# A change to a kernel

A Trainium2 kernel in Tile. Each change is traced through the code before it is run; then its result is given, and at the end why.

## The inputs

From the reference program:

~~~python
D_MODEL = 2048
BATCH = 1
SEQ = 256
DEPTH = 1
D_MIX = D_MODEL
W_ATTN = D_MIX // 4
W_CONV = D_MIX // 4
W_HGRN = D_MIX // 4
W_RET = D_MIX - W_ATTN - W_CONV - W_HGRN
HEAD_DIM = 64
N_ATTN_HEADS = W_ATTN // HEAD_DIM
N_KV_HEADS = 2
WINDOW = 128
ATTN_BLOCK = 128
CONV_WIDTH = 3
HGRN_HEADS = 4
HGRN_DK = W_HGRN // HGRN_HEADS
HGRN_DV = W_HGRN // HGRN_HEADS
HGRN_CHUNK = 64
RET_HEADS = 4
RET_DK = W_RET // RET_HEADS
RET_DV = W_RET // RET_HEADS
RET_CHUNK = 128
N_EXPERTS = 16
N_GROUPS = 4
EXPERTS_PER_GROUP = N_EXPERTS // N_GROUPS
TOP_K = 2
D_EXPERT = 1024
DEEPNORM_ALPHA = (2.0 * DEPTH) ** 0.25
DEEPNORM_BETA = (8.0 * DEPTH) ** -0.25
LN_EPS = 1e-5
HEAD_NORM_EPS = 1e-6
D_IN_PROJ = sum(SPLIT_SIZES)
SPLIT_POINTS = tuple(sum(SPLIT_SIZES[:i + 1]) for i in range(len(SPLIT_SIZES) - 1))
kernel_name = "hybrid_parallel_groups_deepnorm_grouped_moe"
_drawn_inputs = setup_inputs
def setup_inputs(seed: int = 0) -> dict:
    key = jax.random.key(seed)
    ks = jax.random.split(key, 21)
    f32 = jnp.float32
    def nrm(k, shape, scale):
        return jax.random.normal(k, shape, f32) * scale
    gamma0 = 1.0 - 2.0 ** (-5.0 - np.arange(RET_HEADS, dtype=np.float32))
    ret_logit0 = jnp.asarray(np.log(gamma0) - np.log1p(-gamma0), dtype=f32)
    return {
        "x": nrm(ks[0], (BATCH, SEQ, D_MODEL), 1.0),
        "emb_ln_g": 1.0 + nrm(ks[1], (D_MODEL,), 0.02),
        "emb_ln_b": nrm(ks[2], (D_MODEL,), 0.02),
        "w_in": nrm(ks[3], (DEPTH, D_MODEL, D_IN_PROJ), D_MODEL ** -0.5),
        "attn_sink": nrm(ks[4], (DEPTH, N_ATTN_HEADS), 0.5),
        "conv_w": nrm(ks[5], (DEPTH, CONV_WIDTH, W_CONV), CONV_WIDTH ** -0.5),
        "hgrn_lb": nrm(ks[6], (DEPTH, HGRN_HEADS * HGRN_DK), 1.0),
        "hgrn_norm_g": 1.0 + nrm(ks[7], (DEPTH, W_HGRN), 0.02),
        "ret_decay_logit": ret_logit0[None, None, :] + nrm(ks[8], (DEPTH, 2, RET_HEADS), 0.01),
        "ret_norm_g": 1.0 + nrm(ks[9], (DEPTH, W_RET), 0.02),
        "w_out": nrm(ks[10], (DEPTH, D_MIX, D_MODEL), D_MIX ** -0.5 * DEEPNORM_BETA),
        "ln1_g": 1.0 + nrm(ks[11], (DEPTH, D_MODEL), 0.02),
        "ln1_b": nrm(ks[12], (DEPTH, D_MODEL), 0.02),
        "router_w": nrm(ks[13], (D_MODEL, N_EXPERTS), D_MODEL ** -0.5),
        "router_b": nrm(ks[14], (N_EXPERTS,), 0.01),
        "w_gate": nrm(ks[15], (DEPTH, N_EXPERTS, D_MODEL, D_EXPERT), D_MODEL ** -0.5),
        "w_up": nrm(ks[16], (DEPTH, N_EXPERTS, D_MODEL, D_EXPERT), D_MODEL ** -0.5),
        "w_down": nrm(ks[17], (DEPTH, N_EXPERTS, D_EXPERT, D_MODEL), D_EXPERT ** -0.5 * DEEPNORM_BETA),
        "ln2_g": 1.0 + nrm(ks[18], (DEPTH, D_MODEL), 0.02),
        "ln2_b": nrm(ks[19], (DEPTH, D_MODEL), 0.02),
    }
def setup_inputs(seed=0):
    import zlib
    import numpy as np
    out = dict(_drawn_inputs(seed))
    spreads = {}
    factors = {'attn_sink': 92.786,
     'hgrn_norm_g': 23.752,
     'ret_norm_g': 30.106,
     'ln2_g': 22.852,
     'ln2_b': 23.417,
     'router_b': 4.002}
    for name, (base, spread) in spreads.items():
        noise = np.random.default_rng([zlib.crc32(name.encode()), seed]).standard_normal(out[name].shape)
        drawn = base * np.exp(spread * noise) if base else spread * noise
        out[name] = __import__('jax').numpy.asarray(drawn.astype(out[name].dtype))
    for name, factor in factors.items():
        out[name] = (out[name] * factor).astype(out[name].dtype)
    return out
~~~

## The kernel

This version passes the check below. Parts that the changes do not touch are left out, as marked.

~~~python
import math
from contextlib import ExitStack
import concourse.bass as bass
import concourse.tile as tile
from concourse import mybir
from concourse._compat import with_exitstack
from concourse.masks import make_identity
F32 = mybir.dt.float32
F32R = mybir.dt.float32r
BF16 = mybir.dt.bfloat16
I8 = mybir.dt.int8
AF = mybir.ActivationFunctionType
ALU = mybir.AluOpType
AX = mybir.AxisListType
PSUM = bass.MemoryType.PSUM
P = 128
S = 256
D = 2048
KD = D // P
NT = S // P
HEADS = 4
A_HEADS = 8
NE = 16
NG = 4
EG = 4
FE = 1024
CAP = 64
OVF_AT = 4
N_RING_0 = 3
N_RING_A = 11
N_RING_B = 2
N_RING = N_RING_0 + N_RING_A + N_RING_B
WINDOW = 128
LN_EPS = 1e-5
HN_EPS = 1e-6
ALPHA = 2.0 ** 0.25
_SPLIT = dict(a_q=512, a_k=128, a_v=128, c_b=512, c_c=512, c_h=512, g_q=512, g_zf=512, g_zb=512,
              g_i=512, g_o=512, r_q=512, r_k=512, r_v=512, r_g=512)
COL = {}
_o = 0
for _n, _w in _SPLIT.items():
    COL[_n] = _o
    _o += _w
Y_ATTN, Y_CONV, Y_HGRN, Y_RET = 0, 4, 8, 12
WARM = (12, 12, 3, 3, 22)
AHEAD = (3, 6, 9, 11, 14, 16, 19, 21, 24, 27, 29)
GATHER = {0: ((0, 2), (2, 2)), 2: ((4, 4),), 4: ((8, 4),), 6: ((12, 4),)}
def view(ap, offset, dims):
    return bass.AP(tensor=ap.tensor, offset=ap.offset + offset,
                   ap=[list(ap.ap[0])] + [list(d) for d in dims])
@with_exitstack
def encoder_kernel(ctx, tc, x, emb_ln_g, emb_ln_b, w_in, attn_sink, conv_w, hgrn_lb, hgrn_norm_g,
                   ret_decay_logit, ret_norm_g, w_out, ln1_g, ln1_b, router_w, router_b,
                   w_gate, w_up, w_down, ln2_g, ln2_b, out):
    nc = tc.nc
    V, A, G, T = nc.vector, nc.scalar, nc.gpsimd, nc.tensor
    const = ctx.enter_context(tc.tile_pool(name="const", bufs=1, side="left"))
    stat = ctx.enter_context(tc.tile_pool(name="stat", bufs=4, side="left"))
    acc_pool = ctx.enter_context(tc.tile_pool(name="ps_acc", bufs=4, space=PSUM))
    mix_ps = ctx.enter_context(tc.tile_pool(name="ps_mix", bufs=4, space=PSUM))
    def bank(name):
        return mix_ps.tile([P, 512], F32, name=name, tag="mix")
    def abank(name):
        return acc_pool.tile([P, 512], F32, name=name, tag="acc")
    w_cm = tc.tile_pool(name="wstage", bufs=1, side="left")
    wp = w_cm.__enter__()
    y_cm = tc.tile_pool(name="ypool", bufs=1, side="left")
    yp = y_cm.__enter__()
    ring_0 = ctx.enter_context(tc.tile_pool(name="ring_0", bufs=1, side="right",
                                             reuse_waits="tile"))
    m_cm = tc.tile_pool(name="mixing", bufs=1, side="right")
    mp = m_cm.__enter__()
    order = tc.manual_schedule(engines={mybir.EngineType.PE, mybir.EngineType.Pool,
                                        mybir.EngineType.SP})
    order.__enter__()
    rings = [(ring_0, N_RING_0)]
    n_ring = [0]
    spare = []
    fetched = []
    def wtile(name):
        if n_ring[0] == N_RING and spare:
            return spare.pop(0)
        i = n_ring[0] % N_RING
        n_ring[0] += 1
        for pool, n in rings:
            if i < n:
                return pool.tile([P, 2048], F32, name=name, tag="w", bufs=n)
            i -= n
    def load_gate_up(e, k0, wi):
        wt = wtile(f"w{wi}_{e}_{k0}").rearrange("p (k f) -> p k f", k=2)
        nc.sync.dma_start(wt, (w_gate, w_up)[wi][0, e, k0 * P:(k0 + 2) * P, :]
                          .rearrange("(k p) f -> p k f", p=P))
        return wt
    def fetch(n):
        for _ in range(n):
            i = len(fetched)
            fetched.append(load_gate_up(0, i // 2 * 2, i % 2))
    x_sb = const.tile([P, NT, D], F32, name="x_sb")
    for t in range(NT):
        for c in range(2):
            nc.sync.dma_start(x_sb[:, t, c * 1024:(c + 1) * 1024],
                              x[0, t * P:(t + 1) * P, c * 1024:(c + 1) * 1024])
    ident = const.tile([P, P], F32, name="ident")
    make_identity(nc, ident)
    half = const.tile([P, 2 * HEADS], F32, name="half")
    G.memset(half[:], -0.5)
    rows_e = mp.tile([32, P], F32, name="rows_e")
    for i, src in enumerate((emb_ln_g, emb_ln_b)):
        A.dma_start(rows_e[16 * i:16 * i + 16, :], src.rearrange("(k p) -> k p", p=P))
    def wdma(src, k0, c0, n, name):
        raw = wp.tile([P, 2, 512], F32, name=f"raw_{name}", tag="raw", bufs=4)
        nc.sync.dma_start(raw[:, :, :n], src[k0 * P:(k0 + 2) * P, c0:c0 + n]
                          .rearrange("(k p) c -> p k c", p=P))
        return raw
    raws = [wdma(w_in[0], k0, COL["g_zf"], 512, f"g_zf{k0}") for k0 in range(0, 8, 2)]
    NROW = 16 * 4 + 12 + 4 * 3
    rows = const.tile([NROW, P], F32, name="rows")
    R_1G, R_1B, R_2G, R_2B, R_CW, R_HG, R_RG, R_LB = 0, 16, 32, 48, 64, 76, 80, 84
    for r0, n, src in ((R_LB, 4, hgrn_lb[0]), (R_1G, 16, ln1_g[0]), (R_1B, 16, ln1_b[0]),
                       (R_2G, 16, ln2_g[0]), (R_2B, 16, ln2_b[0]), (R_HG, 4, hgrn_norm_g[0]),
                       (R_RG, 4, ret_norm_g[0])):
        nc.sync.dma_start(rows[r0:r0 + n, :], src.rearrange("(k p) -> k p", p=P))
    nc.sync.dma_start(rows[R_CW:R_CW + 12, :], conv_w[0].rearrange("w (k p) -> (w k) p", p=P))
    dl_bc = const.tile([P, 8], F32, name="dl_bc")
    nc.sync.dma_start(dl_bc[:], ret_decay_logit.rearrange("o a h -> o (a h)").broadcast_to([P, 8]))
    sink_bc = const.tile([P, A_HEADS], F32, name="sink_bc")
    nc.sync.dma_start(sink_bc[:], attn_sink.broadcast_to([P, A_HEADS]))
    rb_bc = const.tile([P, NE], F32, name="rb_bc")
    nc.sync.dma_start(rb_bc[:], router_b.rearrange("(o e) -> o e", o=1).broadcast_to([P, NE]))
    rw_sb = const.tile([P, KD, NE], F32, name="rw_sb")
    nc.sync.dma_start(rw_sb[:], router_w.rearrange("(k p) e -> p k e", p=P))
    def blk(name):
        return mp.tile([P, 1024], F32, name=name, tag="blk", bufs=10)
    def rstd_of(dst, var, eps):
        n = var.shape[-1]
        G.tensor_scalar(dst, var, float(eps), None, op0=ALU.add)
        G.tensor_tensor(out=dst, in0=dst, in1=half[:, :n], op=ALU.pow)
    def affine(i, dst, src, scale, shift):
        if i % 2:
            A.activation(dst, src, AF.Identity, bias=shift, scale=scale)
        else:
            V.tensor_scalar(dst, src, scale, shift, op0=ALU.mult, op1=ALU.add)
    masks = const.tile([P, 7, P], I8, name="masks")
    slot = const.tile([P, CAP], F32, name="slot")
    tri = const.tile([P, P], BF16, name="tri")
    ones_bf = const.tile([P, P], BF16, name="ones_bf")
    ones = const.tile([P, P], F32, name="ones")
    lower = const.tile([P, 4, 4], I8, name="lower")
    cols = const.tile([P, NROW], F32, name="cols")
    lbs = const.tile([P, 4, 4], F32, name="lbs")
    lg = const.tile([P, 8], F32, name="lg")
    dabs = mp.tile([P, 384], F32, name="dabs")
    rpos = mp.tile([P, 384], F32, name="rpos")
    rneg = mp.tile([P, 384], F32, name="rneg")
    def col(base, k):
        return cols[:, base + k:base + k + 1]
    zmask = mp.tile([P, P], I8, name="zmask")
    def level_masks(levels):
        for i in levels:
            m = 1 << i
            mk = masks[:, i, :].rearrange("p (n m) -> p n m", m=m)
            G.affine_select(out=mk, in_=zmask.rearrange("p (n m) -> p n m", m=m),
                            pattern=[[-m, P // m], [0, m]], compare_op=ALU.is_ge, fill=1.0,
                            base=0, channel_multiplier=1)
            G.affine_select(out=mk, in_=mk, pattern=[[m, P // m], [0, m]], compare_op=ALU.is_ge,
                            fill=1.0, base=m - 1, channel_multiplier=-1)
    def router_masks():
        G.iota(slot[:], pattern=[[1, CAP]], base=1, channel_multiplier=0,
               allow_small_or_imprecise_dtypes=True)
        G.memset(ones_bf[:], 1.0)
        G.affine_select(out=tri[:], in_=ones_bf[:], pattern=[[1, P]], compare_op=ALU.is_gt, fill=0.0,
                        base=0, channel_multiplier=-1)
        G.memset(ones[:], 1.0)
        G.affine_select(out=lower[:], in_=zmask[:, :16].rearrange("p (a b) -> p a b", a=4),
                        pattern=[[-1, 4], [1, 4]], compare_op=ALU.is_ge,
                        fill=1.0, base=0, channel_multiplier=0)
    def distances():
        rel = mp.tile([P, 384], F32, name="rel", tag="dec", bufs=2)
        G.iota(rel[:], pattern=[[1, 384]], base=-P, channel_multiplier=-1,
               allow_small_or_imprecise_dtypes=True)
        far = mp.tile([P, 384], F32, name="far", tag="dec", bufs=2)
        G.tensor_scalar(rpos[:], rel[:], 0.0, None, op0=ALU.max)
        G.tensor_scalar(rneg[:], rel[:], -1.0, 0.0, op0=ALU.mult, op1=ALU.max)
        G.tensor_add(dabs[:], rpos[:], rneg[:])
        G.tensor_scalar(far[:], dabs[:], float(WINDOW), 1e30, op0=ALU.is_gt, op1=ALU.mult)
        G.tensor_add(dabs[:], dabs[:], far[:])
    def keep_warm(n):
        pw = bank("pw")
        for _ in range(n):
            T.matmul(pw[:, :P], ident[:], ident[:], start=True, stop=True)
    start = tc.manual_schedule(engines={mybir.EngineType.DVE, mybir.EngineType.Activation})
    start.__enter__()
    cols_e = mp.tile([P, 32], F32, name="cols_e")
    hT_hi = mp.tile([P, KD, S], F32R, name="hT_hi")
    hT_lo = mp.tile([P, KD, S], F32R, name="hT_lo")
    st_e = stat.tile([P, NT, 4, 6], F32, name="st_e", bufs=1)
    mv_e = stat.tile([P, NT, 2], F32, name="mv_e", bufs=1)
    rs_e = stat.tile([P, NT], F32, name="rs_e", bufs=1)
    nmr_e = stat.tile([P, 1], F32, name="nmr_e", bufs=1)
    h32 = {}
    def x_part(t, c):
        return x_sb[:, t, c * 512:(c + 1) * 512]
    def x_stats(t, cs):
        for c in cs:
            V.bn_stats(out=st_e[:, t, c, :], in_=x_part(t, c))
    def x_mean(t):
        V.bn_aggr(out=mv_e[:, t, :], in_=st_e[:, t].rearrange("p a b -> p (a b)"))
        rstd_of(rs_e[:, t:t + 1], mv_e[:, t, 1:2], LN_EPS)
    def x_norm(t, c):
        sl = x_part(t, c)
        if t == 0:
            A.activation(sl, sl, AF.Identity, bias=nmr_e[:], scale=rs_e[:, 0:1])
        else:
            V.tensor_scalar(sl, sl, mv_e[:, 1, 0:1], rs_e[:, 1:2], op0=ALU.subtract, op1=ALU.mult)
    def x_turn(t, c):
        pt = bank(f"pt_x{t}_{c}")
        for j in range(4):
            k = c * 4 + j
            T.transpose(pt[:, j * P:(j + 1) * P], x_sb[:, t, k * P:(k + 1) * P], ident[:])
        h32[t, c] = pt, blk(f"h32_{t}_{c}")[:, :512].rearrange("p (j t) -> p j t", j=4)
    def x_affine(t, c, js, i):
        pt, h = h32[t, c]
        for j in js:
            k = c * 4 + j
            affine(i, h[:, j, :], pt[:, j * P:(j + 1) * P], cols_e[:, k:k + 1],
                   cols_e[:, 16 + k:17 + k])
    def x_hi(t, c, j0=0, n=4):
        k0 = c * 4 + j0
        A.copy(hT_hi[:, k0:k0 + n, t * P:(t + 1) * P], h32[t, c][1][:, j0:j0 + n, :])
    def x_lo(t, c, j0=0, n=4):
        k0 = c * 4 + j0
        (V if t else G).tensor_tensor(out=hT_lo[:, k0:k0 + n, t * P:(t + 1) * P],
                                      in0=h32[t, c][1][:, j0:j0 + n, :],
                                      in1=hT_hi[:, k0:k0 + n, t * P:(t + 1) * P].bitcast(F32),
                                      op=ALU.subtract)
    def w_hi(raw, n, name):
        his = [wp.tile([P, 512], F32R, name=f"hi_{name}_{kk}", tag="hi", bufs=4) for kk in range(2)]
        for kk in range(2):
            A.copy(his[kk][:, :n], raw[:, kk, :n])
        return his
    def w_lo(raw, his, n, name, kks=(0, 1)):
        los = []
        for kk in kks:
            lo = wp.tile([P, 512], F32R, name=f"lo_{name}_{kk}", tag="lo", bufs=4)
            V.tensor_sub(lo[:, :n], raw[:, kk, :n], his[kk][:, :n].bitcast(F32))
            los.append(lo)
        return los
    G.memset(zmask[:], 0)
# ... lines 249 to 266 left out
    def first_chunks():
        def w_split(i):
            raw = raws.pop(0) if raws else wdma(w_in[0], 2 * i, COL["g_zf"], 512, f"g_zf{2 * i}")
            hi = w_hi(raw, 512, f"g_zf{2 * i}")
            return hi, w_lo(raw, hi, 512, f"g_zf{2 * i}")
        x_affine(0, 0, range(4), 1)
        x_hi(0, 0)
# ... lines 274 to 279 left out
        keep_warm(WARM[3])
        raw = raws.pop(0)
        hi = w_hi(raw, 512, "g_zf0")
        lo = []
# ... lines 284 to 324 left out
    def constants():
# ... lines 326 to 336 left out
        lt = mp.tile([P, 3, 8], F32, name="lt")
# ... lines 338 to 354 left out
    def pump():
        while tasks:
            try:
                next(tasks[0])
                return
            except StopIteration:
                tasks.pop(0)
    def drain():
        while tasks:
            pump()
    def wload(src, k0, c0, n, name):
        raw = wdma(src, k0, c0, n, name)
        hi = w_hi(raw, n, name)
        return hi, w_lo(raw, hi, n, name)
    def project(name, ft, tf, chunks=None):
        c0 = COL[name]
        n = ft * P + tf
        accs = [abank(f"acc_{name}{i}") for i in range((ft + 1) // 2)]
        acct = [abank(f"act_{name}{t}") for t in range(NT)] if tf else []
        for k0 in range(0, KD, 2):
# ... lines 375 to 393 left out
    y_hi = yp.tile([P, KD, S], F32R, name="y_hi")
    y_lo = yp.tile([P, KD, S], F32R, name="y_lo")
    def split_y(f, src32, n):
        A.copy(y_hi[:, f:f + n, :], src32)
        V.tensor_sub(y_lo[:, f:f + n, :], src32, y_hi[:, f:f + n, :].bitcast(F32))
    def to_y(name, src, f0, gcol):
        y32 = blk(f"y32_{name}").rearrange("p (f s) -> p f s", f=4)
        for fp in range(2):
# ... lines 402 to 415 left out
    def to_tokens(name, acct):
        o = blk(name).rearrange("p (t f) -> p t f", t=NT)
        for t in range(NT):
            A.copy(o[:, t, :], acct[t][:])
        return o
    def silu_gate(name, acct):
        o = blk(f"s_{name}").rearrange("p (t f) -> p t f", t=NT)
        for t in range(NT):
            A.activation(o[:, t, :], acct[t][:], AF.Sigmoid)
            V.tensor_mul(o[:, t, :], o[:, t, :], acct[t][:])
        return o
    QQ = mp.tile([P, 2, HEADS, S], F32, name="QQ", tag="big", bufs=1)
    KK = ring_0.tile([P, 2, HEADS, S], F32, name="KK", tag="w", bufs=N_RING_0)
    TT = []
# ... lines 430 to 453 left out
    def hgrn_levels():
# ... lines 455 to 466 left out
        for lev in range(7):
            m = 1 << lev
            n2 = HEADS * S // (2 * m)
            def part(arr, j, side):
                return view(arr[:, j, 0, :], side * m, [[2 * m, n2], [1, m]])
            def tot(arr, side, n):
                return view(arr[:, 0, :], side * m, [[2 * m, n2], [0, n]])
            km = blk(f"km{m}")
# ... lines 475 to 508 left out
    def hgrn_out(gi, sgo):
        yh = blk("yh").rearrange("p (t f) -> p t f", t=NT)
        for b in range(NT):
# ... lines 512 to 517 left out
            ms = stat.tile([P, HEADS], F32, name=f"ms_h{b}", tag="ms")
            sq = mp.tile([P, 512], F32, name=f"sq_h{b}", tag="tmp", bufs=2)
# ... lines 520 to 542 left out
    def attention(aq, ak, av):
        def scores(g, b):
# ... lines 545 to 559 left out
            mx = stat.tile([P, 4], F32, name=f"mx{b}{g}", tag="mx")
# ... lines 561 to 563 left out
            es = stat.tile([P, 4], F32, name=f"es{b}{g}", tag="es")
# ... lines 565 to 567 left out
            den = stat.tile([P, 4], F32, name=f"den{b}{g}", tag="den")
# ... lines 569 to 576 left out
        def transposed(g, b, sc, pT):
            for hp in range(2):
                pp = bank(f"pp{b}{g}{hp}")
                for hh in range(2):
                    for sb in range(NT):
                        T.transpose(pp[:, (hh * 2 + sb) * P:(hh * 2 + sb + 1) * P],
                                    sc[:, hp * 2 + hh, sb * P:(sb + 1) * P], ident[:])
                V.tensor_copy(pT[hp][:, :, :, b, :], pp.rearrange("p (h s t) -> p h s t", h=2, s=NT))
        def weighted(g, pT):
            po = bank(f"pa{g}")
            for hp in range(2):
                for j in range(2):
                    for sb in range(NT):
                        T.matmul(po[64 * j:64 * j + 64, hp * S:(hp + 1) * S],
                                 av[:, sb, g * 64:(g + 1) * 64],
                                 pT[hp][:, j, sb].rearrange("p b t -> p (b t)"),
                                 start=(sb == 0), stop=(sb == NT - 1))
            split_y(Y_ATTN + 2 * g, po.rearrange("p (f s) -> p f s", f=2), 2)
        held = []
        for g in range(2):
            pT = [blk(f"pT{g}{hp}").rearrange("p (h s b t) -> p h s b t", h=2, s=NT, b=NT)
                  for hp in range(2)]
            for b in range(NT):
# ... lines 600 to 602 left out
                if held:
                    held.pop(0)()
                    yield
                held.append(lambda g=g, b=b, sc=sc, pT=pT: transposed(g, b, sc, pT))
            held.append(lambda g=g, pT=pT: weighted(g, pT))
        yield
        yield
# ... lines 610 to 625 left out
    def value_rows():
        pt = bank("pt_v")
        for t in range(NT):
            T.transpose(pt[:, t * P:(t + 1) * P], vT[:, t * P:(t + 1) * P], ident[:])
        A.copy(akv[:, 512:768], pt[:, :S])
        yield
    tasks.append(value_rows())
    tasks.append(attention(aq, ak, av))
    for c in range(4):
        for par, op in ((emb_ln_g, ALU.mult), (emb_ln_b, ALU.add)):
            bc = mp.tile([P, 512], F32, name=f"bc{c}{op}", tag="tmp", bufs=2)
# ... lines 637 to 641 left out
    def ret_scores(rq, rk, Aret):
        for h in range(HEADS):
            dec = mp.tile([P, 384], F32, name=f"dec{h}", tag="dec", bufs=2)
            V.tensor_scalar(dec[:], rpos[:], lg[:, h:h + 1], None, op0=ALU.mult)
            V.scalar_tensor_tensor(out=dec[:], in0=rneg[:], scalar=lg[:, 4 + h:5 + h], in1=dec[:],
                                   op0=ALU.mult, op1=ALU.add)
            A.activation(dec[:], dec[:], AF.Exp)
            V.tensor_add(dec[:, P:2 * P], dec[:, P:2 * P], ident[:])
            pr = bank(f"pr{h}")
            for b in range(NT):
                T.matmul(pr[:, b * S:(b + 1) * S], rk[:, h, b * P:(b + 1) * P], rq[:, h, :],
                         start=True, stop=True)
            for b in range(NT):
                V.tensor_mul(Aret[:, h, b, :], pr[:, b * S:(b + 1) * S],
                             dec[:, (1 - b) * P:(1 - b) * P + S])
            yield
    def ret_out(Aret, rv, srg):
        yr = blk("yr").rearrange("p (t f) -> p t f", t=NT)
        for b in range(NT):
            po = bank(f"pr_o{b}")
            for h in range(HEADS):
                o = po[:, h * P:(h + 1) * P]
                for sb in range(NT):
                    T.matmul(o, Aret[:, h, sb, b * P:(b + 1) * P], rv[:, sb, h * P:(h + 1) * P],
                             start=(sb == 0), stop=(sb == NT - 1))
            st = stat.tile([P, HEADS, 6], F32, name=f"st_r{b}", tag="st")
            mv = stat.tile([P, HEADS, 2], F32, name=f"mv_r{b}", tag="mvh")
            for h in range(HEADS):
                V.bn_stats(out=st[:, h, :], in_=po[:, h * P:(h + 1) * P])
                V.bn_aggr(out=mv[:, h, :], in_=st[:, h, :])
            rs = stat.tile([P, HEADS], F32, name=f"rs_r{b}", tag="ms")
            rstd_of(rs[:], mv[:, :, 1], HN_EPS)
            for h in range(HEADS):
                sl = yr[:, b, h * P:(h + 1) * P]
                V.tensor_scalar(sl, po[:, h * P:(h + 1) * P], mv[:, h, 0:1], rs[:, h:h + 1],
                                op0=ALU.subtract, op1=ALU.mult)
            G.tensor_mul(yr[:, b, :], yr[:, b, :], srg[:, b, :])
            yield
        yield
        yield
        yield
        yield
        to_y("r", yr, Y_RET, R_RG)
        yield
# ... lines 686 to 692 left out
        A.mul(rk[:, 2 * i:2 * i + 2, :].rearrange("p h s -> p (h s)"), accs[i][:], float(P) ** -0.5)
    Aret = mp.tile([P, HEADS, NT, S], F32, name="Aret", tag="big", bufs=1)
    tasks.append(ret_scores(rq, rk, Aret))
    _, acct = project("r_v", 0, 512)
    rv = to_tokens("rv", acct)
    _, acct = project("r_g", 0, 512)
    srg = silu_gate("r_g", acct)
    tasks.append(ret_out(Aret, rv, srg))
    fetch(1)
    grw = const.tile([P, KD, 2, NE], F32, name="grw")
    rsum = const.tile([P, 2, NE], F32, name="rsum")
    def router_sums():
        for i, base in ((0, R_1G), (1, R_1B)):
            V.tensor_tensor(out=grw[:, :, i, :], in0=rw_sb[:],
                            in1=cols[:, base:base + KD].rearrange("p (k o) -> p k o", o=1)
                            .to_broadcast([P, KD, NE]), op=ALU.mult)
        ksum = stat.tile([P, 2, NE], F32, name="ksum", tag="ksum", bufs=1)
        V.reduce_sum(ksum[:], grw.rearrange("p k i e -> p i e k"), axis=AX.X)
        yield
        pl = bank("prs")
        T.matmul(pl[:, :2 * NE], ones[:], ksum.rearrange("p i e -> p (i e)"), start=True, stop=True)
        V.tensor_copy(rsum[:, 0, :], pl[:, :NE])
        V.tensor_add(rsum[:, 1, :], pl[:, NE:2 * NE], rb_bc[:])
        yield
    tasks.append(router_sums())
    accs, _ = project("c_c", 4, 0)
    cc = blk("cc").rearrange("p (f s) -> p f s", f=4)
# ... lines 720 to 726 left out
    def convolution():
        for f in range(4):
            w = [col(R_CW, 4 * j + f) for j in range(3)]
            V.tensor_scalar(cv[:, f, 0:1], cc[:, f, 0:1], w[1], None, op0=ALU.mult)
            V.tensor_scalar(cv[:, f, 1:S], cc[:, f, 0:S - 1], w[0], None, op0=ALU.mult)
            V.scalar_tensor_tensor(out=cv[:, f, 1:S], in0=cc[:, f, 1:S], scalar=w[1],
                                   in1=cv[:, f, 1:S], op0=ALU.mult, op1=ALU.add)
            V.scalar_tensor_tensor(out=cv[:, f, 0:S - 1], in0=cc[:, f, 1:S], scalar=w[2],
                                   in1=cv[:, f, 0:S - 1], op0=ALU.mult, op1=ALU.add)
            yield
    tasks.append(convolution())
    accs, _ = project("c_b", 4, 0)
    drain()
    for i in range(2):
        sl = cv[:, 2 * i:2 * i + 2, :].rearrange("p f s -> p (f s)")
        V.tensor_mul(sl, sl, accs[i][:])
        split_y(Y_CONV + 2 * i, cv[:, 2 * i:2 * i + 2, :], 2)
    m_cm.__exit__(None, None, None)
    ring_a = ctx.enter_context(tc.tile_pool(name="ring_a", bufs=1, side="right",
                                             reuse_waits="tile"))
    rings.append((ring_a, N_RING_A))
    pre_cm = tc.tile_pool(name="pre", bufs=1, side="right")
    pre = pre_cm.__enter__()
    st1 = const.tile([P, NT, 4, 6], F32, name="st1")
    rlog = const.tile([P, NT, NE], F32, name="rlog")
    strips = const.tile([P, NE], F32, name="strips")
    V.reduce_sum(strips[:], ident.rearrange("p (j e) -> p e j", j=4)[:, :NE, :], axis=AX.X)
    logT = []
    def router_part(n):
        preT = pre.tile([P, NT, 512], F32, name=f"preT{n}", tag="preT")
# ... lines 757 to 763 left out
        if n == 0:
            logT.append(bank("plogT"))
        for j in range(4):
            T.matmul(logT[0][32 * j:32 * j + 32, :S],
                     grw[:, 4 * n + j].rearrange("p i e -> p (i e)"),
                     preT[:, :, j * P:(j + 1) * P], start=(n == 0), stop=(n == 3))
        yield
    warm = const.tile([P, 1], F32, name="warm")
    A.activation(warm[:], y_hi[:, Y_CONV, 0:1].bitcast(F32), AF.Exp, scale=0.0)
    korder = [8, 10, 12, 14, 0, 2, 4, 6]
    for n in range(4):
        acct = [abank(f"wo{n}_{t}") for t in range(NT)]
        for k0 in korder:
            hi, lo = wload(w_out[0], k0, n * 512, 512, f"o{n}_{k0}")
            step = n * 8 + korder.index(k0)
            if step in AHEAD:
                fetch(1)
            for t in range(NT):
# ... lines 782 to 793 left out
        for t in range(NT):
            V.bn_stats(out=st1[:, t, n, :], in_=x_sb[:, t, n * 512:(n + 1) * 512])
        tasks.append(router_part(n))
    drain()
    logS = pre.tile([P, NT, 512], F32, name="logS", tag="preT")[:, 0, :S]
    V.tensor_copy(logS, logT[0][:, :S])
    pl = bank("plog")
    for t in range(NT):
        T.matmul(pl[:, t * NE:(t + 1) * NE], logS[:, t * P:(t + 1) * P], strips[:], start=True,
                 stop=True)
    keep_warm(WARM[4])
    pre_cm.__exit__(None, None, None)
    y_cm.__exit__(None, None, None)
    w_cm.__exit__(None, None, None)
    ring_b = ctx.enter_context(tc.tile_pool(name="ring_b", bufs=1, side="left", reuse_waits="tile"))
    rings.append((ring_b, N_RING_B))
    mo = ctx.enter_context(tc.tile_pool(name="moe", bufs=2, side="left", reuse_waits="tile"))
    mv1 = const.tile([P, NT, 2], F32, name="mv1")
    for t in range(NT):
        V.bn_aggr(out=mv1[:, t, :], in_=st1[:, t].rearrange("p a b -> p (a b)"))
    rs1 = const.tile([P, NT], F32, name="rs1")
    rstd_of(rs1[:], mv1[:, :, 1], LN_EPS)
    nmr1 = const.tile([P, NT], F32, name="nmr1")
    V.scalar_tensor_tensor(out=nmr1[:], in0=mv1[:, :, 0], scalar=-1.0, in1=rs1[:], op0=ALU.mult,
                           op1=ALU.mult)
    def bc_last(ap2, n):
        return ap2.rearrange("p (a o) -> p a o", o=1).to_broadcast([P, ap2.shape[-1], n])
    rt = const.tile([P, 4, NT], F32, name="rt")
# ... lines 822 to 827 left out
    def rows_norm(c):
        for t in range(NT):
            sl = x_sb[:, t, c * 512:(c + 1) * 512]
            A.activation(sl, sl, AF.Identity, bias=nmr1[:, t:t + 1], scale=rs1[:, t:t + 1])
# ... lines 832 to 839 left out
    prob = const.tile([P, NT, NE], F32, name="prob")
    V.tensor_tensor(out=prob[:], in0=rlog[:], in1=bc_last(rt[:, 1, :], NE), op=ALU.mult)
    cmp2 = mo.tile([P, 512], F32, name="cmp2", tag="hh")
    cmp_a, cmp_b = [cmp2[:, 128 * i:128 * i + 128].rearrange("p (n a b) -> p n a b", a=4, b=4)
                    for i in range(2)]
    def ranks(dst, vals, n):
        other = view(vals, 0, [[4, n], [0, 4], [1, 4]])
        mine = view(vals, 0, [[4, n], [1, 4], [0, 4]])
        V.tensor_tensor(out=cmp_a[:, :n], in0=other, in1=mine, op=ALU.is_gt)
        V.tensor_tensor(out=cmp_b[:, :n], in0=other, in1=mine, op=ALU.is_ge)
        V.copy_predicated(cmp_a[:, :n], view(lower[:], 0, [[0, n], [4, 4], [1, 4]]), cmp_b[:, :n])
        V.reduce_sum(dst, cmp_a[:, :n], axis=AX.X)
    probg = prob.rearrange("p t (g e) -> p (t g) e", g=NG)
    rank = const.tile([P, 8, 4], F32, name="rank")
    ranks(rank[:], prob[:, 0, :], 8)
    comb = const.tile([P, 8, 4], F32, name="comb")
    V.scalar_tensor_tensor(out=comb[:], in0=rank[:], scalar=1.5, in1=probg, op0=ALU.is_lt,
                           op1=ALU.mult)
    V.tensor_scalar(rank[:], rank[:], 1.5, None, op0=ALU.is_lt)
    gsc = const.tile([P, 8], F32, name="gsc")
    V.reduce_sum(gsc[:], comb[:], axis=AX.X)
    grank = const.tile([P, 2, 4], F32, name="grank")
    ranks(grank[:], gsc[:], 2)
    sel = const.tile([P, 8, 4], BF16, name="sel")
# ... lines 864 to 870 left out
    T.matmul(pp[:, 2 * NE:3 * NE], ones_bf[:], sel_te[:, 0, :], start=True, stop=False)
    T.matmul(pp[:, 2 * NE:3 * NE], ones_bf[:], sel_te[:, 1, :], start=False, stop=True)
    V.scalar_tensor_tensor(out=rank[:], in0=gr8, scalar=0.5, in1=rank[:], op0=ALU.is_lt,
                           op1=ALU.mult)
    sel32 = rank.rearrange("p (t g) e -> p t (g e)", t=NT)
    posm = const.tile([P, NT, NE], F32, name="posm")
    V.scalar_tensor_tensor(out=posm[:], in0=pp[:, :2 * NE].rearrange("p (t e) -> p t e", t=NT),
                           scalar=1.0, in1=sel32, op0=ALU.add, op1=ALU.mult)
    def gather(pr):
        hot = mo.tile([P, NT, 2, CAP], F32, name=f"hot{pr}", tag="hot", bufs=3)
        V.tensor_tensor(out=hot[:], in0=view(slot[:], 0, [[0, NT], [0, 2], [1, CAP]]),
                        in1=view(posm[:, 0, :], 2 * pr, [[NE, NT], [1, 2], [0, CAP]]),
                        op=ALU.is_equal)
        xg = mo.tile([P, KD, P], F32, name=f"xg{pr}", tag="xg")
        def rows_of(k0, n=4):
            pt = bank(f"pg{pr}_{k0}")
            for j in range(n):
                k = k0 + j
                for t in range(NT):
                    T.matmul(pt[:, j * P:(j + 1) * P], x_sb[:, t, k * P:(k + 1) * P],
                             hot[:, t].rearrange("p e s -> p (e s)"), start=(t == 0),
                             stop=(t == NT - 1))
            for j in range(n):
                k = k0 + j
                affine(j, xg[:, k, :], pt[:, j * P:(j + 1) * P], col(R_1G, k), col(R_1B, k))
        return hot, xg, rows_of
    def gate_up(e, xg, before=None):
        ei = e % 2
        pgu = [abank(f"p{n}{e}") for n in ("g", "u")]
        for k0 in range(0, KD, 2):
            if before is not None:
                before(k0)
            for wi in range(2):
                i = k0 + wi
                wt = fetched[i] if e == 0 and i < len(fetched) else load_gate_up(e, k0, wi)
                for kk in range(2):
                    k = k0 + kk
                    for hf in range(2):
                        T.matmul(pgu[wi][64 * hf:64 * hf + 64, :], xg[:, k, ei * CAP:(ei + 1) * CAP],
                                 wt[:, kk, hf * 512:(hf + 1) * 512], start=(k == 0),
                                 stop=(k == KD - 1))
        return pgu
    hot, xg, rows_of = gather(0)
    accum = mo.tile([P, NT, D], F32, name="accum_w", tag="accum", bufs=1)
    spare += [mo.tile([P, D], F32, name="yy_w", tag="yy", bufs=1)[:],
              mo.tile([P, D], F32, name="xg_w", tag="xg")[:], accum[:, 0, :], accum[:, 1, :]]
    pgu = gate_up(0, xg, lambda k0: [rows_of(*kn) for kn in GATHER.get(k0, ())])
    order.__exit__(None, None, None)
    comb_te = comb.rearrange("p (t g) e -> p t (g e)", t=NT)
    V.reduce_max(rt[:, 2, :], gsc.rearrange("p (t g) -> p t g", t=NT), axis=AX.X)
# ... lines 921 to 923 left out
    cmax = const.tile([P, 1], F32, name="cmax")
    V.reduce_max(cmax[:], pp[:, 2 * NE:3 * NE], axis=AX.X)
    cmax_i = const.tile([P, 1], mybir.dt.int32, name="cmax_i")
    V.tensor_copy(cmax_i[:], cmax[:])
    crest = const.tile([P, NT, NE], F32, name="crest")
    V.scalar_tensor_tensor(out=crest[:], in0=posm[:], scalar=CAP + 0.5, in1=comb_te, op0=ALU.is_gt,
                           op1=ALU.mult)
    def bcast_row(name, base, c):
        pb = bank(name)
        for j in range(4):
            r = base + c * 4 + j
            T.matmul(pb[:, j * P:(j + 1) * P], ident[:NROW, r:r + 1].to_broadcast([NROW, P]),
                     rows[:], start=True, stop=True)
        return pb
    def start_accum():
        for c in range(4):
            sl = slice(c * 512, (c + 1) * 512)
            pb = bcast_row(f"b1g{c}", R_1G, c)
            for t in range(NT):
                V.scalar_tensor_tensor(out=accum[:, t, sl], in0=x_sb[:, t, sl], scalar=ALPHA,
                                       in1=pb[:], op0=ALU.mult, op1=ALU.mult)
            pb = bcast_row(f"b1b{c}", R_1B, c)
            for t in range(NT):
                V.scalar_tensor_tensor(out=accum[:, t, sl], in0=pb[:], scalar=ALPHA,
                                       in1=accum[:, t, sl], op0=ALU.mult, op1=ALU.add)
    eid = const.tile([P, NE], F32, name="eid")
    G.iota(eid[:], pattern=[[1, NE]], base=0, channel_multiplier=0,
           allow_small_or_imprecise_dtypes=True)
    def overflow(t, ht):
# ... lines 953 to 960 left out
        cur = const.tile([P, 1], F32, name=f"ocur{t}")
        V.memset(cur[:], 0.0)
        with tc.For_i(0, NE, 1) as e:
            oh = mo.tile([P, NE], F32, name=f"ooh{t}", tag="ct")
            ce = mo.tile([P, 1], F32, name=f"oce{t}", tag="ct")
            V.scalar_tensor_tensor(out=oh[:], in0=eid[:], scalar=cur[:, 0:1], in1=crest[:, t, :],
                                   op0=ALU.is_equal, op1=ALU.mult)
            V.reduce_sum(ce[:], oh[:], axis=AX.X)
            V.tensor_scalar(cur[:], cur[:], 1.0, None, op0=ALU.add)
            hid = mo.tile([P, 8, P], F32, name=f"ohid{t}", tag="yy", bufs=1)
            def ow(src, name):
                wt = mo.tile([P, 512], F32, name=name, tag="hh")
                nc.sync.dma_start(wt.rearrange("p (o f) -> p o f", o=1),
                                  src.rearrange("o p f -> p o f"))
                return wt
            for fh in range(2):
                pgu = [abank(f"op{n}{t}{fh}") for n in ("g", "u")]
                for k in range(KD):
                    for wi, w in ((0, w_gate), (1, w_up)):
                        wt = ow(w[0, bass.ds(e, 1), k * P:(k + 1) * P, fh * 512:(fh + 1) * 512],
                                f"ow{t}{wi}_{fh}_{k}")
                        for f in range(4):
                            T.matmul(pgu[wi][:, f * P:(f + 1) * P], wt[:, f * P:(f + 1) * P],
                                     ht[:, k, :], start=(k == 0 and f == 0), stop=(k == KD - 1),
                                     skip_group_check=True)
                hv = hid[:, fh * 4:fh * 4 + 4, :].rearrange("p f s -> p (f s)")
                A.activation(hv, pgu[0][:], AF.Sigmoid)
                V.tensor_mul(hv, hv, pgu[0][:])
                V.tensor_mul(hv, hv, pgu[1][:])
            for c in range(4):
                po = bank(f"opo{t}{c}")
# ... lines 992 to 997 left out
                                       op1=ALU.add)
    def hidden(e, pgu, tag="hT"):
        hh = mo.tile([P, 512], F32, name=f"hh{e}", tag="hh")
        A.activation(hh[:], pgu[0][:], AF.Sigmoid)
        V.tensor_mul(hh[:], hh[:], pgu[0][:])
        V.tensor_mul(hh[:], hh[:], pgu[1][:])
        pt = bank(f"pht{e}")
        for j in range(4):
            T.transpose(pt[:, j * P:(j + 1) * P], hh[:, j * P:(j + 1) * P], ident[:])
        hT = mo.tile([P, 4, P], F32, name=f"hT{e}", tag=tag, bufs=1)
        A.copy(hT.rearrange("p j s -> p (j s)"), pt[:])
        return hT
    def down(e, hT, yy):
        p0 = 64 * (e % 2)
        pd = [abank(f"pd{b}{e}") for b in range(2)]
        for fc in range(8):
            wt = wtile(f"wd_{e}_{fc}")
            nc.sync.dma_start(wt[:], w_down[0, e, fc * P:(fc + 1) * P, :])
            hf, j = fc // 4, fc % 4
            for b in range(2):
                for dh in range(2):
                    T.matmul(pd[b][64 * dh:64 * dh + 64, :], hT[:, j, 64 * hf:64 * hf + 64],
                             wt[:, (2 * b + dh) * 512:(2 * b + dh + 1) * 512], start=(fc == 0),
                             stop=(fc == 7))
        for b in range(2):
            for dh in range(2):
                dst = yy[p0:p0 + 64, (2 * b + dh) * 512:(2 * b + dh + 1) * 512]
                (A.copy if dh else V.tensor_copy)(dst, pd[b][64 * dh:64 * dh + 64, :])
    def weights_of(pr, hot):
        hc = mo.tile([P, NT, 2, CAP], F32, name=f"hc{pr}", tag="hot", bufs=3)
        for i in range(2):
            V.tensor_tensor(out=hc[:, :, i, :], in0=hot[:, :, i, :],
                            in1=view(comb[:, 0, :], 2 * pr + i, [[NE, NT], [0, CAP]]), op=ALU.mult)
        pt = bank(f"pct{pr}")
        for t in range(NT):
            T.transpose(pt[:, t * P:(t + 1) * P], hc[:, t].rearrange("p e s -> p (e s)"), ident[:])
        ct = mo.tile([P, S], F32, name=f"ct{pr}", tag="ct")
        V.tensor_copy(ct[:], pt[:, :S])
        return ct
    def scatter(name, ct, yy):
        for c in range(4):
            for t in range(NT):
                ps = bank(f"psc{name}_{t}{c}")
                T.matmul(ps[:], ct[:, t * P:(t + 1) * P], yy[:, c * 512:(c + 1) * 512], start=True,
                         stop=True)
                sl = accum[:, t, c * 512:(c + 1) * 512]
                V.tensor_add(sl, sl, ps[:])
    NP = NE // 2
    pending = None
    for pr in range(NP):
        if pr == OVF_AT:
            scatter(*pending)
            pending = None
            n_max = nc.values_load(cmax_i[0:1, 0:1])
            with tc.If(n_max > CAP):
                ht = mo.tile([P, KD, P], F32, name="ohT", tag="xg")
                for t in range(NT):
                    overflow(t, ht)
        lastp = pr == NP - 1
        if pr > 0:
            pgu = gate_up(2 * pr, xg)
        ct = weights_of(pr, hot)
        hT = hidden(2 * pr, pgu)
        if pending is not None:
            scatter(*pending)
        if not lastp:
            yy = mo.tile([P, D], F32, name=f"yy{pr}", tag="yy", bufs=1)
            down(2 * pr, hT, yy)
        if pr == 0:
            accum = mo.tile([P, NT, D], F32, name="accum", tag="accum", bufs=1)
            start_accum()
        if lastp:
            g2b2 = []
            def before(k0):
                if k0 in (8, 12):
                    gb = wtile(f"ln2_{k0}")
                    for i in range(4):
                        pb = bcast_row(f"b2{k0}{i}", R_2G if k0 == 8 else R_2B, i)
                        A.copy(gb[:, i * 512:(i + 1) * 512], pb[:])
                    g2b2.append(gb)
            pgu = gate_up(2 * pr + 1, xg, before)
        else:
            pgu = gate_up(2 * pr + 1, xg)
            hot_n, xg_n, rows_of = gather(pr + 1)
            for k0 in range(0, KD, 4):
                rows_of(k0)
        hT2 = hidden(2 * pr + 1, pgu, "yy" if lastp else "hT")
        if not lastp:
            down(2 * pr + 1, hT2, yy)
            pending = (f"{pr}", ct, yy)
            hot, xg = hot_n, xg_n
    st2 = const.tile([P, NT, 8, 6], F32, name="st2")
    hTs = (hT, hT2)
    blocks = [(0, 512), (512, 512), (1024, 512), (1536, 256), (1792, 256)]
    def pieces_of(b):
        if b < 4:
            return [[(ei, q * 4, 4) for ei in range(2)] for q in range(2)]
        return [[(0, 0, 4)], [(0, 4, 4)], [(1, 0, 4)], [(1, 4, 4)]]
    loads = {}
    for b, (c0, w) in enumerate(blocks):
        for pieces in pieces_of(b):
            for ei, k0, n in pieces:
                wt = wtile(f"wl{b}_{ei}{k0}")[:, :n * w].rearrange("p (k f) -> p k f", k=n)
                nc.sync.dma_start(wt, w_down[0, NE - 2 + ei, k0 * P:(k0 + n) * P, c0:c0 + w]
                                  .rearrange("(k p) f -> p k f", p=P))
                loads[b, ei, k0] = wt
    def last_scatter(b, pd):
        c0, w = blocks[b]
        yl = mo.tile([P, 512], F32, name=f"yl{b}", tag="hh")[:, :w]
        A.copy(yl, pd[:, :w])
        ps = bank(f"psl{b}0")
        for t in range(NT):
            if w == 512 and t:
                ps = bank(f"psl{b}1")
            o = 0 if w == 512 else t * w
            T.matmul(ps[:, o:o + w], ct[:, t * P:(t + 1) * P], yl, start=True, stop=True)
            if w == 512:
                sl = accum[:, t, c0:c0 + w]
                V.tensor_add(sl, sl, ps[:])
        if w < 512:
            sl = accum[:, :, c0:c0 + w]
            V.tensor_add(sl, sl, ps.rearrange("p (t f) -> p t f", t=NT))
        for t in range(NT):
            for i in range(c0 // S, (c0 + w) // S):
                V.bn_stats(out=st2[:, t, i, :], in_=accum[:, t, i * S:(i + 1) * S])
    pds = []
    with tc.manual_schedule(engines={mybir.EngineType.PE}):
        for b, (c0, w) in enumerate(blocks):
            pds.append(abank(f"pdl{b}"))
            for i, pieces in enumerate(pieces_of(b)):
                for j in range(pieces[0][2]):
# ... lines 1129 to 1136 left out
    mv2 = const.tile([P, NT, 2], F32, name="mv2")
# ... lines 1138 to 1142 left out
    rs2 = const.tile([P, NT], F32, name="rs2")
    rstd_of(rs2[:], mv2[:, :, 1], LN_EPS)
    nmr2 = const.tile([P, NT], F32, name="nmr2")
    parts = {i: (accum[:, i // 4, i % 4 * 512:(i % 4 + 1) * 512], slice(i % 4 * 512, (i % 4 + 1) * 512),
                 i // 4) for i in range(2 * 4)}
    def center_gain(i):
        sl, cs, t = parts[i]
        V.scalar_tensor_tensor(out=sl, in0=sl, scalar=mv2[:, t, 0:1], in1=g2b2[0][:, cs],
                               op0=ALU.subtract, op1=ALU.mult)
    def scale_shift(i):
        sl, cs, t = parts[i]
        V.scalar_tensor_tensor(out=sl, in0=sl, scalar=rs2[:, t:t + 1], in1=g2b2[1][:, cs],
                               op0=ALU.mult, op1=ALU.add)
    def norm(i):
        sl, cs, t = parts[i]
        A.activation(sl, sl, AF.Identity, bias=nmr2[:, t:t + 1], scale=rs2[:, t:t + 1])
    def gain(i, eng):
        sl, cs, t = parts[i]
        eng.tensor_mul(sl, sl, g2b2[0][:, cs])
    def shift(i, eng):
        sl, cs, t = parts[i]
        eng.tensor_add(sl, sl, g2b2[1][:, cs])
    def store(i):
        sl, cs, t = parts[i]
        nc.sync.dma_start(out[0, t * P:(t + 1) * P, cs], sl)
    center_gain(0)
    center_gain(1)
# ... lines 1170 to 1194 left out
    store(7)
    finish.__exit__(None, None, None)
_INS = ['x', 'emb_ln_g', 'emb_ln_b', 'w_in', 'attn_sink', 'conv_w', 'hgrn_lb', 'hgrn_norm_g',
        'ret_decay_logit', 'ret_norm_g', 'w_out', 'ln1_g', 'ln1_b', 'router_w', 'router_b',
        'w_gate', 'w_up', 'w_down', 'ln2_g', 'ln2_b']
def kernel(**inputs):
# ... lines 1201 to 1205 left out
    for name in _INS:
        a = np.ascontiguousarray(inputs[name])
        arrays[f"in_{name}"] = a
        args.append(nc.dram_tensor(f"in_{name}", a.shape, mybir.dt.from_np(a.dtype),
                                   kind="ExternalInput").ap())
    args.append(nc.dram_tensor("out_0", (1, S, D), F32, kind="ExternalOutput").ap())
# ... lines 1212 to 1216 left out
~~~

## The check

Each version is built for the chip and then run in the instruction-level simulator with its race detector on. The run must end, and the outputs must be finite and agree with the reference within bounds. A version can fail by a data race, a semaphore race, a deadlock, NaN or inf, wrong values, a read of memory that it has not written, or a refusal by the build. The simulator fills memory that was never written with NaN and refuses most reads of bytes that still belong to an earlier tile. Tile gives a tile its slot at its first write; tiles of one tag take their slots in the order in which the code first writes them, while other ready work may be reordered; a deadlock over slots is found when the kernel is built.

## Change 1, to the kernel above

~~~diff
--- before.py
+++ after.py
@@ -29,7 +29,8 @@
 N_RING_0 = 3
 N_RING_A = 11
 N_RING_B = 2
-N_RING = N_RING_0 + N_RING_A + N_RING_B
+N_RING_C = 1
+N_RING = N_RING_0 + N_RING_A + N_RING_B + N_RING_C
 WINDOW = 128
 LN_EPS = 1e-5
 HN_EPS = 1e-6
@@ -43,7 +44,7 @@
     _o += _w
 Y_ATTN, Y_CONV, Y_HGRN, Y_RET = 0, 4, 8, 12
 WARM = (12, 12, 3, 3, 22)
-AHEAD = (3, 6, 9, 11, 14, 16, 19, 21, 24, 27, 29)
+AHEAD = (3, 6, 9, 11, 14, 16, 19, 21, 24, 27, 28, 30, 31)
 GATHER = {0: ((0, 2), (2, 2)), 2: ((4, 4),), 4: ((8, 4),), 6: ((12, 4),)}
 def view(ap, offset, dims):
     return bass.AP(tensor=ap.tensor, offset=ap.offset + offset,
@@ -62,6 +63,7 @@
         return mix_ps.tile([P, 512], F32, name=name, tag="mix")
     def abank(name):
         return acc_pool.tile([P, 512], F32, name=name, tag="acc")
+    ring_b = ctx.enter_context(tc.tile_pool(name="ring_b", bufs=1, side="left", reuse_waits="tile"))
     w_cm = tc.tile_pool(name="wstage", bufs=1, side="left")
     wp = w_cm.__enter__()
     y_cm = tc.tile_pool(name="ypool", bufs=1, side="left")
@@ -107,11 +109,15 @@
     rows_e = mp.tile([32, P], F32, name="rows_e")
     for i, src in enumerate((emb_ln_g, emb_ln_b)):
         A.dma_start(rows_e[16 * i:16 * i + 16, :], src.rearrange("(k p) -> k p", p=P))
+    w_raw = [None]
     def wdma(src, k0, c0, n, name):
-        raw = wp.tile([P, 2, 512], F32, name=f"raw_{name}", tag="raw", bufs=4)
-        nc.sync.dma_start(raw[:, :, :n], src[k0 * P:(k0 + 2) * P, c0:c0 + n]
-                          .rearrange("(k p) c -> p k c", p=P))
-        return raw
+        if k0 % 4 == 0:
+            raw = ring_b.tile([P, 4, 512], F32, name=f"raw_{name}", tag="w", bufs=N_RING_B)
+            for h in range(0, 4, 2):
+                nc.sync.dma_start(raw[:, h:h + 2, :n], src[(k0 + h) * P:(k0 + h + 2) * P, c0:c0 + n]
+                                  .rearrange("(k p) c -> p k c", p=P))
+            w_raw[0] = raw
+        return w_raw[0][:, k0 % 4:k0 % 4 + 2, :]
     raws = [wdma(w_in[0], k0, COL["g_zf"], 512, f"g_zf{k0}") for k0 in range(0, 8, 2)]
     NROW = 16 * 4 + 12 + 4 * 3
     rows = const.tile([NROW, P], F32, name="rows")
@@ -127,7 +133,7 @@
     nc.sync.dma_start(sink_bc[:], attn_sink.broadcast_to([P, A_HEADS]))
     rb_bc = const.tile([P, NE], F32, name="rb_bc")
     nc.sync.dma_start(rb_bc[:], router_b.rearrange("(o e) -> o e", o=1).broadcast_to([P, NE]))
-    rw_sb = const.tile([P, KD, NE], F32, name="rw_sb")
+    rw_sb = wp.tile([P, KD, NE], F32, name="rw_sb")
     nc.sync.dma_start(rw_sb[:], router_w.rearrange("(k p) e -> p k e", p=P))
     def blk(name):
         return mp.tile([P, 1024], F32, name=name, tag="blk", bufs=10)
@@ -140,11 +146,11 @@
             A.activation(dst, src, AF.Identity, bias=shift, scale=scale)
         else:
             V.tensor_scalar(dst, src, scale, shift, op0=ALU.mult, op1=ALU.add)
-    masks = const.tile([P, 7, P], I8, name="masks")
+    masks = wp.tile([P, 7, P], I8, name="masks")
     slot = const.tile([P, CAP], F32, name="slot")
     tri = const.tile([P, P], BF16, name="tri")
     ones_bf = const.tile([P, P], BF16, name="ones_bf")
-    ones = const.tile([P, P], F32, name="ones")
+    ones = wp.tile([P, P], F32, name="ones")
     lower = const.tile([P, 4, 4], I8, name="lower")
     cols = const.tile([P, NROW], F32, name="cols")
     lbs = const.tile([P, 4, 4], F32, name="lbs")
@@ -699,7 +705,7 @@
     srg = silu_gate("r_g", acct)
     tasks.append(ret_out(Aret, rv, srg))
     fetch(1)
-    grw = const.tile([P, KD, 2, NE], F32, name="grw")
+    grw = wp.tile([P, KD, 2, NE], F32, name="grw")
     rsum = const.tile([P, 2, NE], F32, name="rsum")
     def router_sums():
         for i, base in ((0, R_1G), (1, R_1B)):
@@ -744,7 +750,7 @@
     m_cm.__exit__(None, None, None)
     ring_a = ctx.enter_context(tc.tile_pool(name="ring_a", bufs=1, side="right",
                                              reuse_waits="tile"))
-    rings.append((ring_a, N_RING_A))
+    rings += [(ring_a, N_RING_A), (ring_b, N_RING_B)]
     pre_cm = tc.tile_pool(name="pre", bufs=1, side="right")
     pre = pre_cm.__enter__()
     st1 = const.tile([P, NT, 4, 6], F32, name="st1")
@@ -805,8 +811,8 @@
     pre_cm.__exit__(None, None, None)
     y_cm.__exit__(None, None, None)
     w_cm.__exit__(None, None, None)
-    ring_b = ctx.enter_context(tc.tile_pool(name="ring_b", bufs=1, side="left", reuse_waits="tile"))
-    rings.append((ring_b, N_RING_B))
+    ring_c = ctx.enter_context(tc.tile_pool(name="ring_c", bufs=1, side="left", reuse_waits="tile"))
+    rings.append((ring_c, N_RING_C))
     mo = ctx.enter_context(tc.tile_pool(name="moe", bufs=2, side="left", reuse_waits="tile"))
     mv1 = const.tile([P, NT, 2], F32, name="mv1")
     for t in range(NT):
@@ -877,7 +883,7 @@
     V.scalar_tensor_tensor(out=posm[:], in0=pp[:, :2 * NE].rearrange("p (t e) -> p t e", t=NT),
                            scalar=1.0, in1=sel32, op0=ALU.add, op1=ALU.mult)
     def gather(pr):
-        hot = mo.tile([P, NT, 2, CAP], F32, name=f"hot{pr}", tag="hot", bufs=3)
+        hot = mo.tile([P, NT, 2, CAP], F32, name=f"hot{pr}", tag="hot", bufs=2)
         V.tensor_tensor(out=hot[:], in0=view(slot[:], 0, [[0, NT], [0, 2], [1, CAP]]),
                         in1=view(posm[:, 0, :], 2 * pr, [[NE, NT], [1, 2], [0, CAP]]),
                         op=ALU.is_equal)
@@ -1004,7 +1010,8 @@
         pt = bank(f"pht{e}")
         for j in range(4):
             T.transpose(pt[:, j * P:(j + 1) * P], hh[:, j * P:(j + 1) * P], ident[:])
-        hT = mo.tile([P, 4, P], F32, name=f"hT{e}", tag=tag, bufs=1)
+        hT = mo.tile([P, 4, P], F32, name=f"hT{e}", tag=tag,
+                     bufs=2 if tag == "xg" else 1)
         A.copy(hT.rearrange("p j s -> p (j s)"), pt[:])
         return hT
     def down(e, hT, yy):
@@ -1024,7 +1031,7 @@
                 dst = yy[p0:p0 + 64, (2 * b + dh) * 512:(2 * b + dh + 1) * 512]
                 (A.copy if dh else V.tensor_copy)(dst, pd[b][64 * dh:64 * dh + 64, :])
     def weights_of(pr, hot):
-        hc = mo.tile([P, NT, 2, CAP], F32, name=f"hc{pr}", tag="hot", bufs=3)
+        hc = mo.tile([P, NT, 2, CAP], F32, name=f"hc{pr}", tag="hot", bufs=2)
         for i in range(2):
             V.tensor_tensor(out=hc[:, :, i, :], in0=hot[:, :, i, :],
                             in1=view(comb[:, 0, :], 2 * pr + i, [[NE, NT], [0, CAP]]), op=ALU.mult)
@@ -1070,7 +1077,8 @@
             g2b2 = []
             def before(k0):
                 if k0 in (8, 12):
-                    gb = wtile(f"ln2_{k0}")
+                    gb = mo.tile([P, D], F32, name=f"ln2_{k0}", tag="xg" if k0 == 8 else "yy",
+                                 bufs=2 if k0 == 8 else 1)
                     for i in range(4):
                         pb = bcast_row(f"b2{k0}{i}", R_2G if k0 == 8 else R_2B, i)
                         A.copy(gb[:, i * 512:(i + 1) * 512], pb[:])
@@ -1081,7 +1089,7 @@
             hot_n, xg_n, rows_of = gather(pr + 1)
             for k0 in range(0, KD, 4):
                 rows_of(k0)
-        hT2 = hidden(2 * pr + 1, pgu, "yy" if lastp else "hT")
+        hT2 = hidden(2 * pr + 1, pgu, "xg" if lastp else "hT")
         if not lastp:
             down(2 * pr + 1, hT2, yy)
             pending = (f"{pr}", ct, yy)
~~~

### Trace

**Step 1. Hunks in order.**
- `N_RING` becomes 3+11+2+1 = 17.
- `AHEAD` grows from 11 to 13 steps; with the single `fetch(1)`, 14 prefetches instead of 12.
- `ring_b` opens at the top, below `wstage` on the left.
- `wdma` loads four k-blocks into a `ring_b` tile [P,4,512], tag "w", bufs 2, only when `k0 % 4 == 0`, and returns a half.
- `rw_sb`, `masks`, `ones`, `grw` move from `const` to `wp`.
- `ring_b` joins `rings` with `ring_a`; `ring_c` (1 slot) opens where `ring_b` did.
- Tag "hot" drops from 3 slots to 2 (`hot` and `hc`).
- `hidden` accepts tag "xg" with bufs 2; `hT2` of the last pair goes to "xg".
- `gb` leaves the ring: gain on "xg", bias on "yy".

**Step 2. Does `wdma` return the right rows?** The start-up list uses k0 = 0, 2, 4, 6: two tiles, filling both slots. k0=0 writes `raw[:, 0:2]` from blocks 0,1 and `raw[:, 2:4]` from blocks 2,3; k0=2 returns `w_raw[0][:, 2:4, :]`, blocks 2,3. `w_split(i)` continues with 8, 10, 12, 14; `project` runs `range(0, KD, 2)`; `korder = [8, 10, 12, 14, 0, 2, 4, 6]`. In each, a k0 ≡ 2 mod 4 directly follows its partner with the same `c0` and `n`. `w_hi` and `w_lo` read only `[:, kk, :n]`, the columns the DMA wrote. The bodies of `project` and `first_chunks` are partly left out. The raw tile is 2048 fp32, 8 KiB, equal to a `wtile` of the same tag. A third raw tile needs the first one's readers, `A.copy` and `V.tensor_sub`, which are written earlier.

**Step 3. Do prefetches take a `ring_b` slot that `wdma` still needs?** `KK` is allocated from `ring_0` directly and does not advance `n_ring`. The first `fetch(1)` takes i=0. The 13 AHEAD steps take i=1..13: i=1,2 in `ring_0`, i=3..13 in `ring_a` (11 slots). The last is at step 31, i=13. No prefetch reaches i=14, so `ring_b` serves only raw tiles until the w_out loop ends. In `gate_up(0)`, `i < len(fetched)` holds for i ≤ 13; k0=14 loads i=14, 15 into `ring_b`, after the last raw tile. i=16 goes to `ring_c`, appended by then. At `n_ring[0] == 17` the four spares are handed out.

**Step 4. Where do the spares land now?** Expert 0 uses 16 gate/up tiles. `down(0)` fc=0 takes i=16; fc=1..4 take `yy_w`, `xg_w`, `accum[:, 0]`, `accum[:, 1]`. Before the change the spares went to fc=0..3. `yy0` shares the one "yy" slot with `yy_w`; its first write is the evacuation after fc=7, later than the matmuls reading `yy_w`. The real `accum` is first written in `start_accum`, after `down(0)`. Both follow the release of their spare.

**Step 5. Are the moved tiles read after `w_cm.__exit__`?** `rw_sb` is read in `router_sums`, `grw` in `router_sums` and `router_part`, `ones` in the `prs` matmul; the `drain()` calls finish those before the exit. The router after the exit uses `ones_bf`, `lower`, `slot` and `tri`, still in `const`. `masks` is built by `level_masks`; its readers are in left-out lines, and no printed line after the exit names it. Lines 822–870 are partly left out.

**Step 6. Space.** Mixing phase: raw was 4×4 KiB in `wp`, now 2×8 KiB in `ring_b`; no growth. Expert phase: `ring_c` adds 8192 bytes per partition. Freed from `const`: 1024 + 896 + 512 + 2048 = 4480; "hot" gives up 1024. Net growth is 2688 bytes; the total cannot be formed from the printed lines.

**Step 7. Tag "hot" with two slots.** Write order: hot0, hc0, hot1, hc1, …. hc0 reads hot0 and takes the second slot. hot1 needs hot0 free: its readers are the `rows_of` matmuls of pair 0 and the `hc0` products, all written earlier. hc1 needs hc0 free; hc0's readers are the `pct0` transposes. With hot(pr) live, the other slot held hc(pr−1), already copied to `ct`. The last, hc7, follows hc6 the same way. Two slots suffice.

**Step 8. Tag "xg" before the last pair.** Two slots. xg0 and `xg_w`; xg1 follows `xg_w`, freed in `down(0)`. At pr=4, xg4 is live and `ohT` takes the slot of xg3, whose last readers are in `gate_up(7)`. This sequence is unchanged up to xg7.

**Step 9. Tag "xg" in the last pair.** At pr=7 xg7 holds one slot, read by `gate_up(14)` and `gate_up(15)` through `xg[:, k, ei * CAP:(ei + 1) * CAP]` up to k=15. In `gate_up(15, xg, before)`, k0=8 allocates `ln2_8` with `tag="xg"`, first written by `A.copy(gb[:, i * 512:(i + 1) * 512], pb[:])`. xg6 is released after `gate_up(13)`, so `ln2_8` takes its slot and holds it until `center_gain` and `gain` read `g2b2[0]` at the end. At k0=12, `ln2_12` takes "yy": yy6's last readers are in `scatter(*pending)`, written before `gate_up(15)`, and no yy7 is allocated since `lastp` holds. `ohid` ended at pr=4.

**Step 10. Does `hT2` find a slot?** It is the third "xg" tile in this stretch: xg7, `ln2_8`, hT15. The suspicion is a cycle if it waits on `ln2_8`, because the final layer norm needs the last down matmuls, which read `hTs`. Write order on the tag is xg6, xg7, `ln2_8`, hT15. `ln2_8` replaced xg6; hT15 replaces xg7, both under alternation and under a free pool. xg7's last reader is the k=15 matmul of `gate_up(15)`, and `A.copy(hT.rearrange(...), pt[:])` already depends on it through `pgu`, `hh` and the transposes. The slot is free by then. hT14 stays alone on tag "hT"; hT13 was released by `down(13)`. The [P,4,P] tile fits an 8 KiB slot, and `bufs=2` agrees with the pool's default for "xg".

**Step 11. Ring at the tail.** `wtile` calls outside the spares: 14 experts × 24 − 4 = 332, plus 32 for experts 14 and 15, gives 364; the `wl` loads number 4×4 + 4 = 20, indices 364..383, i = 7..16, then 0..9. Each reuse lands 17 allocations back. Loads 17–19 (block 4) wait for the first three loads of block 0, read by block 0's matmuls; those lines (1129–1136) are left out, but the loop runs b upward. Removing the two long-lived `ln2` tiles from the ring leaves every ring tile short-lived.

**Step 12. Forecast.** No printed line shows a fault. The riskiest new access is the write of hT15 into "xg" while `ln2_8` is held; it is closed by xg7's last read, the `stop=(k == KD - 1)` matmul, preceding the copy. What remains possible is a space refusal from the 2688 extra bytes, then a slot cycle under the manual order with two raw slots in left-out code. A pass is expected.

Verdict before the run: it passes the check (chance of passing: 77 in 100).

### Result

The version passed the check.

## Why change 1 passed

A near version deadlocked:

~~~text
DeadlockException: Deadlock detected!
Tile wl1_14_9668 (needed by I-9669, InstDMACopy from kernel.py::1107) is waiting for a slot of tag 'w' of pool 'ring_c' (bufs=1); all of that tag's slots are held by ln2_8_9544.
If the tiles on a line above must be live at the same time, raise bufs= for their tag or give some of them another tag.
  line 1218, in kernel: with tile.TileContext(nc) as tc:
~~~

From that version to this one:

~~~diff
--- before.py
+++ after.py
@@ -1011,5 +1011,6 @@
         for j in range(4):
             T.transpose(pt[:, j * P:(j + 1) * P], hh[:, j * P:(j + 1) * P], ident[:])
-        hT = mo.tile([P, 4, P], F32, name=f"hT{e}", tag=tag, bufs=1)
+        hT = mo.tile([P, 4, P], F32, name=f"hT{e}", tag=tag,
+                     bufs=2 if tag == "xg" else 1)
         A.copy(hT.rearrange("p j s -> p (j s)"), pt[:])
         return hT
@@ -1077,5 +1078,6 @@
             def before(k0):
                 if k0 in (8, 12):
-                    gb = wtile(f"ln2_{k0}")
+                    gb = mo.tile([P, D], F32, name=f"ln2_{k0}", tag="xg" if k0 == 8 else "yy",
+                                 bufs=2 if k0 == 8 else 1)
                     for i in range(4):
                         pb = bcast_row(f"b2{k0}{i}", R_2G if k0 == 8 else R_2B, i)
@@ -1088,5 +1090,5 @@
             for k0 in range(0, KD, 4):
                 rows_of(k0)
-        hT2 = hidden(2 * pr + 1, pgu, "yy" if lastp else "hT")
+        hT2 = hidden(2 * pr + 1, pgu, "xg" if lastp else "hT")
         if not lastp:
             down(2 * pr + 1, hT2, yy)
~~~

The place most likely to break is the tail, where two layer-norm tiles stay live until the end while weight tiles rotate. The rule comes from the code and the message: a tile waits for a free slot of its tag, and `ring_c` has one.

In the near version `gb = wtile(f"ln2_{k0}")` drew from the ring. Ring allocations before expert 15 number 332 + 16 = 348; k0 = 0, 2, 4, 6 add 8, so `ln2_8` is allocation 356, and 356 mod 17 = 16, the `ring_c` slot. Allocation 373 is the next with i = 16: the `wl` loads start at 366, and the eighth is `wl1_14`, the tile the message names. `ln2_8` is released only after `center_gain` and `gain`, which need `mv2`, which needs block 1's down matmuls, which read `wl1_14`. Tile found the cycle while building, so no program resulted.

The original has the same `wtile` line, but with 16 tiles per round 356 mod 16 = 4 and 361 mod 16 = 9, both in the 11-slot `ring_a`.

This version moves both out: `tag="xg" if k0 == 8 else "yy"`. `ln2_8` follows xg6, `ln2_12` follows yy6, and `hT2` on "xg" takes xg7's slot, whose readers precede it through `pgu`.

The trace in hindsight. Steps 9 to 11 decided it: 9 and 10 placed `ln2_8`, `ln2_12` and `hT2` on freed slots, and 11 noted that the ring lost its long-lived tiles. Step 11 did not compute that `ln2_8` would otherwise land on the single `ring_c` slot, and step 12 ranked the "xg" write as the main risk instead. The counts of 364 ring tiles, 20 `wl` loads and 2688 bytes hold. The 14 prefetches of steps 1 and 3 count only the printed `fetch` calls, so step 3's claim that no prefetch reaches `ring_b` is not established: further calls in left-out lines would send the last `AHEAD` steps there, without changing the ring indices at the tail. Steps 2, 3, 5 and 11 rested partly on left-out lines, and step 6 could not form the total. The result settles space, the two-slot raw tiles under the manual order, and the readers of `masks`, for the build and the simulator; on a chip, not run.

To carry over. When the length of a ring spread over several pools changes, recompute the index modulo the new length for every long-lived tile drawn from it. Check whether it lands in a pool so small that a later load, which its own last reader depends on, has no slot.
